# A change to a kernel

A Trainium2 kernel in raw Bass. Each change is traced through the code before it is run; then its result is given, and at the end why.

## The inputs

From the reference program:

~~~python
D_MODEL = 1024
BATCH = 1
SEQ = 512
DEPTH = 2
GRID_W = 64
CTX_LEN = 256
EPS = 1e-6
F32 = jnp.float32
HEAD_DIM = 64
GROUP_W = D_MODEL // 2
D_FF = 256 * ((8 * D_MODEL // 3 + 255) // 256)
N_MOD = 9
NA_HEADS = GROUP_W // HEAD_DIM
NA_WIN_R = 8
NA_WIN_C = 16
NA_QBLK = 16
NA_STRIP = NA_QBLK + NA_WIN_C
SSD_HEADS = GROUP_W // HEAD_DIM
SSD_P = HEAD_DIM
SSD_GROUPS = 2
SSD_STATE = 128
SSD_CONV = 4
SSD_CHUNK = 128
SSD_CONV_CH = GROUP_W + 2 * SSD_GROUPS * SSD_STATE
LRU_W = GROUP_W
LRU_BLOCKS = LRU_W // HEAD_DIM
LRU_BS = LRU_W // LRU_BLOCKS
LRU_CONV = 4
LRU_C = 8.0
DIFF_HEADS = GROUP_W // (2 * HEAD_DIM)
DIFF_QBLK = 128
ROPE_BASE = 10000.0
AB_SPLITS = (GROUP_W, GROUP_W, GROUP_W, GROUP_W, SSD_CONV_CH, 2 * SSD_HEADS)
AB_IN = sum(AB_SPLITS)
CD_SPLITS = (LRU_W, LRU_W, GROUP_W, GROUP_W, GROUP_W)
CD_IN = sum(CD_SPLITS)
kernel_name = 'hybrid_na_ssd_rglru_diffattn_prefix_dit'
~~~

The reference program's inputs, by name, type and shape:

~~~text
x: float32 [1, 512, 1024]
c: float32 [1, 1024]
ctx: float32 [1, 256, 1024]
c_ctx: float32 [1024]
w_mod: float32 [2, 1024, 9216]
b_mod: float32 [2, 9216]
norm_g: float32 [2, 3, 1024]
ffn_w1: float32 [2, 2, 1024, 2816]
ffn_w3: float32 [2, 2, 1024, 2816]
ffn_w2: float32 [2, 2, 2816, 1024]
ab_w_in: float32 [1, 1024, 3088]
ab_w_out: float32 [1, 1024, 1024]
na_q_g: float32 [1, 64]
na_k_g: float32 [1, 64]
na_rpb: float32 [1, 8, 15, 31]
ssd_conv_w: float32 [1, 4, 1024]
ssd_conv_b: float32 [1, 1024]
ssd_dt_bias: float32 [1, 2, 8]
ssd_a_log: float32 [1, 2, 8]
ssd_d: float32 [1, 8]
ssd_norm_g: float32 [1, 512]
cd_w_in: float32 [1, 1024, 2560]
cd_w_out: float32 [1, 1024, 1024]
lru_conv_w: float32 [1, 4, 512]
lru_conv_b: float32 [1, 512]
lru_wa: float32 [1, 2, 8, 64, 64]
lru_ba: float32 [1, 2, 512]
lru_wx: float32 [1, 2, 8, 64, 64]
lru_bx: float32 [1, 2, 512]
lru_lambda: float32 [1, 2, 512]
diff_q_g: float32 [1, 64]
diff_k_g: float32 [1, 64]
diff_lambda: float32 [1, 4, 64]
diff_subln_g: float32 [1, 128]
~~~

## The kernel

This version passes the check below. Parts that the changes do not touch are left out, as marked.

~~~python
from contextlib import ExitStack
import numpy as np
import concourse.bass as bass
import concourse.mybir as mybir
from concourse.alu_op_type import AluOpType as ALU
F32 = mybir.dt.float32
F32R = mybir.dt.float32r
ACT = mybir.ActivationFunctionType
AX = mybir.AxisListType
P = 128
D = 1024
NLAT, NCTX = 512, 256
T = NLAT + NCTX
KC = D // P
DFF = 2816
FC = DFF // P
FH = FC // 2
NMT = 9 * KC
# ... lines 19 to 21 left out
LT = NLAT // P
GRID_W, ROWS = 64, 8
SEGS = ((0, NLAT, 0), (NLAT, T, 1))
# ... lines 25 to 30 stand in the diff
RPB_RUN = 7 * RPB_ROW + 32 + 16
RPB_LEN = RPB_PAD + 8 * RPB_HEAD + 48
LAM_INIT = 0.8 - 0.6 * float(np.exp(-0.3))
# ... lines 34 to 36 left out
UP, DOWN = 2 * FH, KC
# ... lines 38 to 52 left out
NPAR = _c
CCOL = {n: (i * P, (i + 1) * P) for i, n in enumerate(("ident", "ones", "blk", "trif", "trib", "swap"))}
NCON = 6 * P
def build(nc, dr, upto=99):
    ctx = ExitStack()
    with ctx:
        arena0 = 2048
        def at(name, shape, word, dt=F32):
            return nc.alloc_sbuf_tensor_at(name, shape, dt, offset=arena0 + 4 * word)
        w = 0
        x = at("x", [P, KC, T], w); w += KC * T
        XH = w
# ... lines 65 to 67 left out
        H = w
# ... lines 69 to 72 left out
        raw = [at(f"raw{s}", [P, FH * P], w + s * FH * P) for s in range(2)]; w += 2 * FH * P
# ... lines 74 to 84 left out
        con = at("con", [P, NCON], w); w += NCON
        par = at("par", [P, NPAR], w); w += (NPAR + 7) // 8 * 8
        M = at("M", [P, 2 * NMT, 2], w); w += 4 * NMT
        modA = at("modA", [P, 6, KC, 2], w); w += 6 * KC * 2
        modG = at("modG", [P, 6, KC, 2], w); w += 6 * KC * 2
        sc = at("sc", [P, KC, 2], w); w += 2 * KC
        eps = at("eps", [P, 1], w); w += 8
        mcol = at("mcol", [P, 3, 2], w); w += 8
        FREE = w
        LIMIT = (229368 - arena0) // 4
        def cst(n):
# ... lines 96 to 102 stand in the diff
        kq = at("kq", [P, 8, T], w); w += 8 * T
        zs = at("zs", [P, 4, T], w); w += 4 * T
        cv = at("cv", [P, 8, T], w); w += 8 * T
        dtT = at("dtT", [16, T], H + 8 * T)
        VT0 = w
        vT = at("vT", [P, 4, T], w); w += 4 * T
        assert w <= MR + 3 * D
# ... lines 110 to 112 left out
        vsa = at("vsa", [P, 6, 512], XH + 4 * T)
# ... lines 114 to 173 left out
        G = [ctx.enter_context(nc.psum_tensor(f"G{s}", [P, 1024], F32)) for s in range(2)]
        NP = ctx.enter_context(nc.psum_tensor("NP", [P, 1024], F32))
        B67 = ctx.enter_context(nc.psum_tensor("B67", [P, 1024], F32))
# ... lines 177 to 188 stand in the diff
        scb0_landed, scb0_ready, scb_landed, scb_ready = (sem("scb0_landed"), sem("scb0_ready"), sem("scb_landed"),
                                                          sem("scb_ready"))
        sc_ready, eps_set, prep_done = sem("sc_ready"), sem("eps_set"), sem("prep_done")
        sq_done, ssq_acc, norm_sum, norm_ln, rstd_ready = (sem("sq_done"), sem("ssq_acc"), sem("norm_sum"),
                                                           sem("norm_ln"), sem("rstd_ready"))
        v_ready, aff_done, xn_hi, xn_ready = sem("v_ready"), sem("aff_done"), sem("xn_hi"), sem("xn_ready")
# ... lines 195 to 197 left out
        coef = small("coef", [P, 8, 8])
# ... lines 199 to 207 left out
        wdt_landed, wdt_hi, wdt_lo, dt_mm, dt_copied, dt_turned, dt_abs, dt_exp, dt_set, dve_chain = (
            sem(n) for n in ("wdt_landed", "wdt_hi", "wdt_lo", "dt_mm", "dt_copied", "dt_turned", "dt_abs", "dt_exp", "dt_set", "dve_chain"))
        qg_set, kq_sq, kq_sum, kq_ln, kq_rs, kq_done = (sem(n) for n in ("qg_set", "kq_sq", "kq_sum", "kq_ln", "kq_rs", "kq_done"))
# ... lines 211 to 219 stand in the diff
                             "st_mm", "hm_set", "h_set"))
        r_mm, d_ready, l_ready, e_ready, m_ready, xdt_ready, y_mm, y_read, gz_done = (
# ... lines 222 to 234 stand in the diff
        SCHED = []
        for p_ in range(5):
            if p_ < 4:
# ... lines 238 to 248 left out
        NU = 40
        def strip(ap, n, width, c0):
            return ap.rearrange("p (r w) -> p r w", w=GRID_W)[:, :, c0:c0 + width]
        def vtile(g):
# ... lines 253 to 258 stand in the diff
            def load(t, slot, n, src, nk):
                if not (isinstance(t, int) and t < 2):
                    sp.wait_ge(lo_done, t - 1)
                sp.dma_start(raw[slot][:, 0:nk * P], src).then_inc(raw_landed[slot], 16)
            def load_tiles(base, count, dram, nk, row0=0):
                with sp.Fori(0, count // 2) as i:
                    for s in range(2):
                        src = dram[bass.ds(i * 2 + (row0 + s), 1)].rearrange("a p n -> (a p) n")
                        if base == 0:
                            sp.wait_ge(lo_done, i * 2 + (s + 1))
                            src = dram[bass.ds(i * 2 + (row0 + s + 2), 1)].rearrange("a p n -> (a p) n")
                            sp.dma_start(raw[s][:, 0:nk * P], src).then_inc(raw_landed[s], 16)
                        else:
                            load(i * 2 + (base + s), s, None, src, nk)
            def load_ffn(f, base):
                for h in range(2):
                    b = base + h * (UP + DOWN)
                    r = (f * 2 + h) * UP
                    if b == 0:
                        load_tiles(0, UP - 2, dr["w13"], KC, r)
# ... lines 279 to 298 stand in the diff
                load_tiles(AB, AB_IN_T, dr["abin"], KC)
                sp.wait_ge(kq_done, 8)
                for r in range(ROWS):
                    base = dr["rpb"]
                    src = bass.AP(tensor=base.tensor, offset=RPB_PAD + (7 - r) * RPB_ROW - 1,
                                  ap=[[RPB_LEN, 16], [RPB_HEAD, 8], [1, RPB_RUN]])
                    sp.dma_start(rb[16 * r:16 * r + 16, :, :], src).then_inc(rb_landed, 16)
                sp.wait_ge(cv_ready, 8)
                sp.dma_start(namask[:], dr["mask"]).then_inc(mask_landed, 16)
                load_tiles(ABO, AB_OUT_T, dr["about"], KC)
# ... lines 309 to 313 left out
            if upto >= 3:
                load_tiles(CD, 2, dr["cdin"], KC)
                sp.wait_ge(psum_free[0], CD // 2)
                sp.wait_ge(psum_free[1], CD // 2)
                sp.dma_start(rope[:], dr["rope"]).then_inc(rope_landed, 16)
                load_tiles(CD + 2, CD_IN_T - 2, dr["cdin"], KC, 2)
                sp.wait_ge(kq_done, 16)
                sp.dma_start(lruw[:].rearrange("p a n -> p (a n)"), dr["lruw"]).then_inc(lruw_landed, 16)
                load_tiles(CDO, CD_OUT_T, dr["cdout"], KC)
                load_ffn(3, BASE["ffn3"])
            for s in range(2):
                sp.wait_ge(psum_free[s], fin // 2)
            sp.dma_start(dr["out"], x[:, :, 0:NLAT] if upto >= 3 else x[:]).then_inc(out_stored, 16)
            sp.wait_ge(out_stored, 16)
        @block.tensor
        def _(pe):
# ... lines 330 to 349 left out
            def ffn(f, n, base, segs):
                for h in range(2):
# ... lines 352 to 357 left out
                    def pair(i):
                        for s in range(2):
                            gemm(i * 2 + (b + s), s, i + b // 2, KC, xh, xl, segs, xn if s == 0 else None)
# ... lines 361 to 368 left out
            def ab_in_pe():
                b = AB
                for c in range(AB_IN_T):
# ... lines 372 to 381 left out
                    if c == 10:
                        pe.wait_ge(wdt_lo, 1)
                        for k in range(KC):
                            wk = slice(16 * k, 16 * k + 16)
# ... lines 386 to 395 left out
            def na_pe():
# ... lines 397 to 399 left out
                for g in range(10):
# ... lines 401 to 405 left out
                    for c in range(4):
                        src = (vst[g % 2][:, P * c:P * c + P] if g < 8
# ... lines 408 to 477 left out
            def ssd_pe():
                pe.wait_ge(cv_ready, 8)
                for q in range(9):
# ... lines 481 to 484 left out
                    for c in range(4):
                        tt = q if q < 6 else 2 * (q - 6) + c // 2
                        src = cv[:, c if q < 6 else 4 + c % 2, P * tt:P * tt + P]
# ... lines 488 to 510 left out
                def prep_y(u):
                    tt, g, st = u // 2, u % 2, u % 2
# ... lines 513 to 530 left out
                def y(u):
                    tt, g, st = u // 2, u % 2, u % 2
# ... lines 533 to 577 left out
            def cd_in_pe():
                for c in range(CD_IN_T):
# ... lines 580 to 600 left out
                    if 0 <= i < 8:
# ... lines 602 to 606 left out
                        src = k2[:, i, 0:NLAT] if i < 4 else q2[:, i - 4, :]
                        pe.matmul((B6, B7)[i % 2], cst("swap"), src, start=True, stop=True).then_inc(rope_mm, 1)
            def cd_mid_pe():
# ... lines 610 to 637 left out
                def turn(a):
                    pe.wait_ge(w_done, a + 1)
                    if a:
                        pe.wait_ge(wt_ready, a)
                    for k in range(NT):
                        mm = pe.transpose(NP[:, P * k:P * k + P], wb[a % 2][:, P * k:P * k + P], cst("ident"))
                    mm.then_inc(tr2_done, 1)
                def values(a):
                    pe.wait_ge(wt_ready, a + 1)
# ... lines 647 to 652 left out
                    mm.then_inc(pv2_done, 1)
# ... lines 654 to 670 left out
            def cd_out_pe():
                def ready(k):
                    if k == 0:
                        pe.wait_ge(cd_cat, 4)
# ... lines 675 to 677 left out
                    gemm(CDO + c, c % 2, (CDO + c) // 2, KC, xh, xl, LSEG, ready if c == 0 else None)
            def cd_pe():
                cd_in_pe()
# ... lines 681 to 695 stand in the diff
                ab_pe()
            if upto >= 2:
                norm(2, SEGS)
# ... lines 699 to 711 left out
        def _(act):
            def split_hi(t, slot, n, nk):
                act.wait_ge(raw_landed[slot], n * 16 + 16)
                if not (isinstance(t, int) and t < 2):
                    act.wait_ge(mm_done, t - 1)
                act.activation(wh[slot][:, 0:nk * P], raw[slot][:, 0:nk * P], ACT.Copy).then_inc(hi_done, 1)
# ... lines 718 to 729 left out
            def load_scb(n):
                act.dma_start(scb[:], dr["ccb"]).then_inc(scb_landed, 16)
                act.wait_ge(scb_landed, 16 * n)
                act.activation(scb[:], scb[:], ACT.Silu).then_inc(scb_ready, 1)
            def up(b, hb, look, mods, ns):
                def pair(i, nk, mods=None, more=False):
                    split_hi(i * 2 + (b + 2), 0, i + (b // 2 + 1), nk)
                    act.wait_ge(mm_done, i * 2 + (b + 1))
                    if not (isinstance(i, int) and i == 0 and b == 0):
                        act.wait_ge(psum_free[1], i + b // 2)
                    act.activation(g1s[:, 0:ns], G[0][:, 0:ns], ACT.Silu).then_inc(psum_free[0], 1)
                    split_hi(i * 2 + (b + 3), 1, i + (b // 2 + 1), nk)
                    act.wait_ge(psum_free[1], i + (b // 2 + 1))
                    act.activation(hh[:, bass.ds(i, 1), 0:ns].rearrange("p a n -> p (a n)"), hf[:, 0:ns],
                                   ACT.Copy).then_inc(h_hi, 1)
                    if mods is not None:
                        sum_mods(i + mods)
                        if more:
                            load_mods(i + (mods + 1))
# ... lines 749 to 837 left out
            def na_act():
# ... lines 839 to 841 left out
                def expo(u):
# ... lines 843 to 845 left out
                    st = nst[:, u % 4, :]
# ... lines 847 to 860 left out
                def out_hi(gi):
                    act.wait_ge(ot_done, gi + 1)
                    src = (B6, B7)[gi % 2].rearrange("p (c t) -> p c t", c=4)
# ... lines 864 to 874 left out
            def ssd_act():
# ... lines 876 to 882 left out
                for u in range(12):
                    st = u % 2
                    act.wait_ge(d_ready, 8 * (u + 1))
                    for d in range(2):
                        act.activation(sL[st][d][:], sL[st][d][:], ACT.Exp).then_inc(l_ready, 1)
# ... lines 888 to 905 left out
            def cd_in_act():
# ... lines 907 to 914 left out
                def add_bias(i):
                    act.wait_ge(conv_done, 8 + i + 1)
                    for a, e, o in ((0, NLAT, 0), (NLAT, T, 3)):
                        ins = act.activation(xc[:, i, a:e], cb[i % 2][:, a + o:e + o], ACT.Identity,
                                             bias=pr("lcb")[:, i:i + 1])
                    ins.then_inc(cv_ready, 1)
                for c in range(CD_IN_T):
# ... lines 922 to 930 stand in the diff
                            act.wait_ge(v2_done, tt + 1)
                            act.activation(vtok[:, tt, :], (B6, B7)[tt % 2], ACT.Copy).then_inc(v2_ready, 1)
                    if 4 <= c < 12:
# ... lines 934 to 946 left out
                    if 12 <= c < 16:
# ... lines 948 to 952 left out
                        act.activation(pad[i % 2][:, 517:517 + NCTX], G[s][:, NLAT:T], ACT.Copy).then_inc(psum_free[s], 1)
# ... lines 954 to 957 left out
                    if c >= 16:
                        act.wait_ge(mm_done, t + 1)
                        act.activation(gate[:, c - 16, :], G[s][:, 0:NLAT], ACT.Gelu_apprx_tanh).then_inc(psum_free[s], 1)
            def cd_mid_act():
                act.wait_ge(coef_set, 1)
                def gates(p_):
                    for d in range(2):
                        for g, (dst, bias) in enumerate(((lR, "lba"), (lI, "lbx"))):
                            act.wait_ge(gate_mm, 4 * p_ + 2 * d + g + 1)
                            if p_:
                                act.wait_ge(lru_h, p_)
# ... lines 969 to 981 left out
                def hi(p_):
                    act.wait_ge(lru_o, p_ + 1)
                    act.activation(xh[:, p_, 0:NLAT], hsum[:, p_, :], ACT.Copy).then_inc(lru_hi, 1)
                def att(a):
                    if a < NA2:
                        for s in range(2):
                            act.wait_ge(max2_ready, 2 * a + s + 1)
                            if a >= 2:
                                act.wait_ge(w_done, a - 1)
                            act.activation(pb[a % 2][s][:], G[s][:, 0:T], ACT.Exp, bias=st2[:, a % 4, s:s + 1],
                                           accum_out=st2[:, a % 4, 2 + s:3 + s]).then_inc(p2_ready, 1)
                    if 2 <= a <= NA2 + 1:
                        act.wait_ge(tr2_done, a - 1)
                        if a >= 4:
                            act.wait_ge(pv2_done, a - 3)
                        act.activation(wtb[a % 2][:], NP[:, 0:T], ACT.Copy).then_inc(wt_ready, 1)
# ... lines 998 to 1019 left out
                for qt in range(4):
                    act.wait_ge(ov_ready, qt + 1)
                    act.activation(xh[:, 4:8, P * qt:P * qt + P], ovb[qt % 2][:].rearrange("p (h t) -> p h t", h=4), ACT.Copy
# ... lines 1023 to 1029 stand in the diff
                square(j, 0, x[:, j, :], T)
            split_hi(0, 0, 0, KC)
            split_hi(1, 1, 0, KC)
# ... lines 1033 to 1058 left out
        def _(dve):
            def split_lo(t, slot, nk):
                dve.wait_ge(hi_done, t + 1)
                dve.tensor_tensor(wl[slot][:, 0:nk * P], raw[slot][:, 0:nk * P],
                                  wh[slot][:, 0:nk * P].bitcast(F32), ALU.subtract).then_inc(lo_done, 1)
            def dot(tile, s, scv, out):
                return dve.scalar_tensor_tensor(B67[:], tile, 1.0, scv[:, s, :], ALU.mult, ALU.mult, accum_out=out)
            def dot_mods(it, mods_first):
# ... lines 1067 to 1070 left out
                for j in range(3):
                    if j or not (isinstance(it, int) and it == 0):
                        dve.wait_ge(mod_dot, it * 3 + j)
                    dot(mraw[:, j, :], 0, scb, mcol[:, j, 0:1]).then_inc(mod_dot, 1)
            def set_mods(it):
                dve.wait_ge(mod_sum, it * 3 + 3)
                c0 = it * 3 + 24
                dve.tensor_tensor(M[:, bass.ds(c0, 3), :], mcol[:],
                                  pr("bmod")[:, bass.ds(c0, 3)].unsqueeze(2).to_broadcast([P, 3, 2]),
                                  ALU.add).then_inc(mod_set, 1)
            def up(b, hb, look, mods, ns):
                def pair(i, nk):
                    split_lo(i * 2 + (b + 2), 0, nk)
                    if mods is not None and nk == KC:
                        dot_mods(i + mods, mods < 20)
                    dve.wait_ge(mm_done, i * 2 + (b + 2))
                    dve.wait_ge(psum_free[0], i + (b // 2 + 1))
                    if not (isinstance(i, int) and i == 0 and hb == 0):
                        dve.wait_ge(h_ready, i + hb)
                    dve.tensor_tensor(hf[:, 0:ns], g1s[:, 0:ns], G[1][:, 0:ns], ALU.mult).then_inc(psum_free[1], 1)
                    split_lo(i * 2 + (b + 3), 1, nk)
                    dve.wait_ge(h_hi, i + (hb + 1))
                    hs = [t_[:, bass.ds(i, 1), 0:ns].rearrange("p a n -> p (a n)") for t_ in (hl, hh)]
                    dve.tensor_tensor(hs[0], hf[:, 0:ns], hs[1].bitcast(F32), ALU.subtract).then_inc(h_ready, 1)
# ... lines 1095 to 1102 stand in the diff
                for i in range(DOWN // 2):
                    for s in range(2):
                        t = d + 2 * i + s
                        dve.wait_ge(mm_done, t + 1)
                        for a, b, c in segs:
                            j = 2 * i + s
                            ins = dve.scalar_tensor_tensor(x[:, j, a:b], G[s][:, a:b], modG[:, n, j, c:c + 1],
                                                           x[:, j, a:b], ALU.mult, ALU.add)
                        ins.then_inc(psum_free[s], 1)
                        nk = look if i == DOWN // 2 - 1 else same
                        if nk:
                            split_lo(t + 2, s, nk)
            def prep(n, it):
                dve.wait_ge(mod_set, it)
                c0 = (n // 3) * NMT + 3 * KC * (n % 3)
# ... lines 1118 to 1126 stand in the diff
                def rest(j):
                    dve.wait_ge(xn_hi, 8 * n + j + 1)
                    dve.tensor_tensor(xl[:, j, 0:ns], yn[j % 2][:, 0:ns], xh[:, j, 0:ns].bitcast(F32),
                                      ALU.subtract).then_inc(xn_ready, 1)
                for j in range(KC):
# ... lines 1132 to 1134 left out
                    for a, b, c in segs:
                        ins = dve.tensor_scalar(yn[j % 2][:, a:b], vn[j % 2][:, a:b], modA[:, n, j, c:c + 1],
                                                M[:, c0 + j, c:c + 1], ALU.mult, ALU.add)
# ... lines 1138 to 1141 left out
            def ffn(f, n, base, look, mods, segs):
                for h in range(2):
                    b = base + h * (UP + DOWN)
                    up(b, (2 * f + h) * FH, FH, None if mods is None else mods + 10 * h, segs[-1][1])
                    down(b + UP, KC if h == 0 else look, FH, n, segs)
# ... lines 1147 to 1151 left out
            def log1p_exp(e, den, s_, s2, p_):
                chain(dve.tensor_scalar(den, e, 2.0, None, ALU.add))
                chain(dve.reciprocal(den, den))
                chain(dve.tensor_tensor(s_, e, den, ALU.mult))
                chain(dve.tensor_tensor(s2, s_, s_, ALU.mult))
                chain(dve.tensor_scalar(p_, s2, 1.0 / 19, None, ALU.mult))
                for q in (17, 15, 13, 11, 9, 7, 5, 3):
# ... lines 1159 to 1165 stand in the diff
                    dve.wait_ge(kq_rs, i + 1)
                    dve.scalar_tensor_tensor(kq[:, i, :], kq[:, i, :], qg8[:, i // 4:i // 4 + 1], rstd[:],
                                             ALU.mult, ALU.mult).then_inc(kq_done, 1)
                def conv(i):
# ... lines 1170 to 1173 left out
                    src, dst = pad[i % 2], cb[i % 2]
                    for k in range(4):
                        tap = pr("scw")[:, 4 * i + k:4 * i + k + 1]
                        if k == 0:
                            ins = dve.tensor_scalar(dst[:], src[:, 0:771], tap, None, ALU.mult)
# ... lines 1179 to 1184 left out
                for c in range(AB_IN_T):
                    t, s = AB + c, c % 2
                    if c < 12:
                        dve.wait_ge(mm_done, t + 1)
                        dst = vT[:, c, :] if c < 4 else kq[:, c - 4, :]
                        if c < 8:
                            dve.tensor_copy(dst, G[s][:, 0:T]).then_inc(psum_free[s], 1)
                        else:
                            dve.tensor_copy(dst[:, 0:NLAT].rearrange("p (n r c) -> p n r c", n=4, c=16),
                                            G[s][:, 0:NLAT].rearrange("p (r n c) -> p n r c", n=4, c=16))
                            dve.tensor_copy(dst[:, NLAT:T], G[s][:, NLAT:T]).then_inc(psum_free[s], 1)
# ... lines 1196 to 1224 left out
            def na_dve():
# ... lines 1226 to 1229 left out
                for g in range(8):
                    if g >= 2:
                        dve.wait_ge(vt_done, g - 1)
# ... lines 1233 to 1235 left out
                def biased_max(u):
                    dve.wait_ge(s_done, u + 1)
                    st, bank = nst[:, u % 4, :], G[0][:, 512 * (u % 2):512 * (u % 2) + 512]
                    if u == 0:
                        dve.wait_ge(vs_ready, 10)
                    if u < 32:
                        dve.wait_ge(bm_ready, u + 1)
                        if u >= 2:
                            dve.wait_ge(p_ready, u - 1)
                        dve.tensor_tensor(nsS[u % 2][:], bank, bm[u % 2][:], ALU.add).then_inc(na_biased, 1)
                        dve.wait_ge(na_biased, u + 1)
                        dve.tensor_reduce(st[:, 0:1], nsS[u % 2][:], AX.X, ALU.max, negate=True).then_inc(nmax_ready, 1)
                    else:
                        dve.tensor_reduce(st[:, 0:2], bank.rearrange("p (w k) -> p w k", w=2), AX.X, ALU.max, negate=True
                                          ).then_inc(nmax_ready, 1)
                def scale_out(u):
# ... lines 1252 to 1259 stand in the diff
                    for w_ in range(nw):
                        o = NP[:, 512 * (u % 2) + 64 * w_:512 * (u % 2) + 64 * w_ + 64]
                        ins = dve.tensor_scalar(onorm[(u // 8 + w_) % 2][:, 64 * h:64 * h + 64], o, st[:, 4 + w_:5 + w_], None,
                                                ALU.mult)
                    ins.then_inc(o_read, 1)
                def out_lo(gi):
                    dve.wait_ge(cat_hi, gi + 1)
                    src = (B6, B7)[gi % 2].rearrange("p (c t) -> p c t", c=4)
                    if gi < 4:
                        for c in range(4):
                            ins = dve.tensor_tensor(cat_view(xl, gi)[:, c], src[:, c].rearrange("p (r w) -> p r w", w=16),
# ... lines 1271 to 1283 left out
            def ssd_dve():
# ... lines 1285 to 1309 left out
                def decays(u):
                    tt, g, st = u // 2, u % 2, u % 2
# ... lines 1312 to 1323 left out
                def weights(u):
                    tt, g, st = u // 2, u % 2, u % 2
                    v3 = lambda ap: ap.rearrange("p (h i) -> p h i", h=4)
                    dve.wait_ge(cb_set, 2 * (u + 1))
                    for d in range(2):
                        dve.wait_ge(l_ready, 2 * u + d + 1)
                        dve.tensor_tensor(v3(sL[st][d][:]), v3(sL[st][d][:]),
                                          cbm[st][d][:].unsqueeze(1).to_broadcast([P, 4, P]), ALU.mult).then_inc(m_ready, 1)
# ... lines 1332 to 1351 left out
                for c in range(5):
                    if c < 4:
# ... lines 1354 to 1356 left out
                        dve.scalar_tensor_tensor(vg[c % 2][:], gy[:, c, :], pr("ssdg")[:, c:c + 1], rsg[:], ALU.mult, ALU.mult
                                                 ).then_inc(vg_ready, 1)
                    if c >= 1:
                        dve.wait_ge(gcat_hi, c)
                        dve.tensor_tensor(xl[:, 3 + c, :], vg[(c - 1) % 2][:], xh[:, 3 + c, :].bitcast(F32), ALU.subtract
# ... lines 1362 to 1368 stand in the diff
                                             accum_out=dl[:, q:q + 1]).then_inc(dl_set, 1)
                chain(dve.tensor_scalar(qg2[:, 1:2], pr("dqg"), HD ** -0.5, None, ALU.mult))
                chain(dve.tensor_copy(qg2[:, 0:1], pr("dkg")))
                dve.tensor_scalar(dg[:, 0:1], pr("subg"), 1.0 - LAM_INIT, None, ALU.mult).then_inc(dg_set, 1)
# ... lines 1373 to 1377 left out
                def rotate(i):
                    dve.wait_ge(rope_mm, i + 1)
                    dve.wait_ge(rope_landed, 16)
# ... lines 1381 to 1386 left out
                    dve.tensor_tensor(ap, t1b[i % 2][:], t2b[:], ALU.add).then_inc(rope_done, 1)
                def conv(i):
# ... lines 1389 to 1392 left out
                    src, dst = pad[i % 2], cb[i % 2]
# ... lines 1394 to 1403 left out
                for c in range(CD_IN_T):
                    t, s = CD + c, c % 2
                    if c < 12:
                        dve.wait_ge(mm_done, t + 1)
                        if c < 8:
                            dve.tensor_copy(vT2[:, c, :] if c < 4 else k2[:, c - 4, :], G[s][:, 0:T]).then_inc(psum_free[s], 1)
# ... lines 1410 to 1432 left out
            def cd_mid_dve():
                def comp(p_):
                    for d in range(2):
# ... lines 1436 to 1438 left out
                        dve.scalar_tensor_tensor(lR[d][:], lX[d][:], 1.0, lR[d][:], ALU.add, ALU.mult).then_inc(lru_m, 1)
                def scan(p_):
                    for d in range(2):
# ... lines 1442 to 1444 left out
                        if d == 0:
# ... lines 1446 to 1448 left out
                            dve.tensor_tensor_scan(hsum[:, p_, :], A_[:, 0:NLAT], B_[:, 0:NLAT], X_[:, T - 1:T],
                                                   ALU.mult, ALU.add).then_inc(scan_l, 1)
                        else:
                            dve.tensor_tensor_scan(X_[:, T - 1:NLAT - 1:-1], A_[:, T - 1:NLAT - 1:-1],
                                                   B_[:, T - 1:NLAT - 1:-1], 0.0, ALU.mult, ALU.add).then_inc(scan_c, 1)
                            dve.wait_ge(scan_c, e + 1)
                            dve.tensor_tensor_scan(X_[:, NLAT - 1::-1], A_[:, NLAT - 1::-1], B_[:, NLAT - 1::-1],
                                                   X_[:, NLAT:NLAT + 1], ALU.mult, ALU.add).then_inc(scan_l, 1)
                    dve.wait_ge(scan_l, 2 * p_ + 2)
                    dve.tensor_tensor(hsum[:, p_, :], hsum[:, p_, :], lX[1][:, 0:NLAT], ALU.add).then_inc(lru_h, 1)
                def gated(p_):
                    dve.wait_ge(lru_h, p_ + 1)
                    dve.tensor_tensor(hsum[:, p_, :], hsum[:, p_, :], gate[:, p_, :], ALU.mult).then_inc(lru_o, 1)
                def lo(p_):
                    dve.wait_ge(lru_hi, p_ + 1)
                    dve.tensor_tensor(xl[:, p_, 0:NLAT], hsum[:, p_, :], xh[:, p_, 0:NLAT].bitcast(F32), ALU.subtract
                                      ).then_inc(cd_cat, 1)
                def att(a):
                    if a >= 4:
                        b = a - 4
                        dve.wait_ge(pv2_done, b + 1)
                        dve.tensor_scalar(onq[b // 4][:, P * (b % 4):P * (b % 4) + P], (B6, B7)[b % 2][:, 0:P],
                                          st2[:, b % 4, 4:5], None, ALU.mult).then_inc(on_done, 1)
                    if a < NA2:
                        for s in range(2):
                            dve.wait_ge(s2_done, 2 * a + s + 1)
                            dve.tensor_reduce(st2[:, a % 4, s:s + 1], G[s][:, 0:T], AX.X, ALU.max, negate=True
                                              ).then_inc(max2_ready, 1)
                    if 1 <= a <= NA2:
                        b = a - 1
                        st = st2[:, b % 4, :]
# ... lines 1480 to 1490 stand in the diff
                                                 ).then_inc(w_done, 1)
                dve.wait_ge(dlam_set, 1)
# ... lines 1493 to 1503 left out
                dve.wait_ge(dg_set, 1)
# ... lines 1505 to 1508 left out
                for qt in range(5):
# ... lines 1510 to 1514 left out
                    if qt:
                        q = qt - 1
                        dve.wait_ge(oq_hi, qt)
# ... lines 1518 to 1542 stand in the diff
            if upto >= 1:
                prep(1, 20)
                norm(1, SEGS)
# ... lines 1546 to 1566 left out
        def _(pool):
# ... lines 1568 to 1589 left out
            def ab_pool():
# ... lines 1591 to 1593 left out
                for u in range(32):
                    n, h = u // 8, u % 8
                    if u >= 2:
                        pool.wait_ge(na_biased, u - 1)
# ... lines 1598 to 1615 left out
                for u in range(12):
                    tt, g, st = u // 2, u % 2, u % 2
# ... lines 1618 to 1621 left out
                    for d in range(2):
                        pool.tensor_tensor(xdt[st][d][:].rearrange("p (h q) -> p h q", q=64),
# ... lines 1624 to 1627 left out
                        gate(tt - 1)
                gate(5)
            def cd_pool():
# ... lines 1631 to 1637 stand in the diff
                    pool.tensor_tensor(t1b[i % 2][:], src, rope[:, 0, :], ALU.mult).then_inc(t1_ready, 1)
                for p_ in range(4):
                    for d in range(2):
# ... lines 1641 to 1664 left out
def host_arrays(a):
    f = np.float32
    def tiles(w_, cols=None):
        k, n = w_.shape
        return np.ascontiguousarray(w_.reshape(k // P, P, n // P, P).transpose(2, 1, 0, 3)).reshape(n // P, P, k)
    def vec(v):
        return np.asarray(v).reshape(-1, P).T
    out = {}
# ... lines 1673 to 1680 stand in the diff
        for h in range(2):
            t1, t3 = tiles(a["ffn_w1"][i, h]), tiles(a["ffn_w3"][i, h])
            w13.append(np.stack([t1, t3], 1).reshape(2 * FC, P, D))
            for q in range(2):
                w2.append(tiles(a["ffn_w2"][i, h][q * FH * P:(q + 1) * FH * P]))
    out["w13"], out["w2"] = np.concatenate(w13), np.concatenate(w2)
    abw, gw = a["ab_w_in"][0], 512
    order = [(2 * gw, 3 * gw), (gw, 2 * gw), (0, gw), (4 * gw, 6 * gw), (3 * gw, 4 * gw)]
    out["abin"] = np.concatenate([tiles(abw[:, p:q]) for p, q in order])
    out["wdt"] = np.ascontiguousarray(abw[:, 6 * gw:].reshape(KC, P, 16).transpose(1, 0, 2)).reshape(P, KC * 16)
    out["about"] = tiles(a["ab_w_out"][0])
# ... lines 1692 to 1707 left out
    par = {
# ... lines 1709 to 1725 left out
    con = {"ident": np.eye(P, dtype=f), "ones": np.ones((P, P), f),
# ... lines 1727 to 1732 left out
    pair = (i % 64) // 2
# ... lines 1734 to 1743 left out
def kernel(**inputs):
# ... lines 1745 to 1748 left out
    dr = {k: nc.dram_tensor("in_" + k, v.shape, F32, kind="ExternalInput").ap() for k, v in arrays.items()}
    dr["out"] = nc.dram_tensor("out_t", (P, KC, NLAT), F32, kind="ExternalOutput").ap()
# ... lines 1751 to 1754 left out
~~~

## The check

Each version is built for the chip and then run in the instruction-level simulator with its race detector on. The run must end, and the outputs must be finite and agree with the reference within bounds. A version can fail by a data race, a semaphore race, a deadlock, NaN or inf, wrong values, a read of memory that it has not written, or a refusal by the build. The simulator fills memory that was never written with NaN and refuses most reads of bytes that still belong to an earlier tile.

## Change 1, to the kernel above

~~~diff
--- before.py
+++ after.py
@@ -25,6 +25,9 @@
 LSEG = ((0, NLAT, 0),)
 STRIP0 = (0, 8, 24, 32)
 STRIP_OFF = (0, 8, 8, 16)
+PE_MINI = (1, 3, 5, 7, 9, 11, 13)
+DVE_MINI = (0, 2, 4, 6, 8, 10, 12, 14, 15)
+MINI_GROUPS = ((0, 1, 2), (3, 4, 5, 6), (7, 8, 9, 10), (11, 12, 13), (14, 15))
 RPB_PAD = 32
 RPB_ROW = 31
 RPB_HEAD = 15 * 31
@@ -96,7 +99,8 @@
             return con[:, CCOL[n][0]:CCOL[n][1]]
         def pr(n):
             return par[:, PCOL[n][0]:PCOL[n][1]]
-        mini = [at(f"mini{s}", [P, 4, D], H + s * 4 * D) for s in range(4)]
+        mini = [at(f"mini{j}", [P, D], XH + j * D) for j in range(2 * KC)]
+        gmini = [at(f"gmini{s}", [P, 4, D], H + 4 * D + s * 8 * D) for s in range(2)]
         scb0 = at("scb0", [P, 2, D], MR)
         scb = at("scb", [P, 2, D], SQ)
         w = H
@@ -177,12 +181,13 @@
         B6, B7 = B67[:, 0:512], B67[:, 512:1024]
         def sem(name):
             return ctx.enter_context(nc.semaphore(name))
-        con_landed, x_landed, out_stored = sem("con_landed"), sem("x_landed"), sem("out_stored")
+        par_landed, con_landed, x_landed, out_stored = sem("par_landed"), sem("con_landed"), sem("x_landed"), sem("out_stored")
         raw_landed = [sem("raw_landed0"), sem("raw_landed1")]
         hi_done, lo_done, mm_done = sem("hi_done"), sem("lo_done"), sem("mm_done")
         psum_free = [sem("psum_free0"), sem("psum_free1")]
         h_hi, h_ready = sem("h_hi"), sem("h_ready")
-        mini_landed = [sem(f"mini_landed{s}") for s in range(4)]
+        mini_landed = [sem(f"mini_landed{q}") for q in range(len(MINI_GROUPS))]
+        gmini_landed, gate_prep = sem("gmini_landed"), sem("gate_prep")
         mini_mm, mini_dot, mini_set = sem("mini_mm"), sem("mini_dot"), sem("mini_set")
         mod_landed, mod_dot, mod_prod, mod_sum, mod_set = (sem("mod_landed"), sem("mod_dot"), sem("mod_prod"),
                                                            sem("mod_sum"), sem("mod_set"))
@@ -211,9 +216,9 @@
         pad_zero, conv_tap, conv_done, cv_ready = (sem(n) for n in ("pad_zero", "conv_tap", "conv_done", "cv_ready"))
         rb_landed, mask_landed, bm_zero, bm_ready = (sem(n) for n in ("rb_landed", "mask_landed", "bm_zero", "bm_ready"))
         vst_ready = sem("vst_ready")
-        vt_done, vs_ready, s_done, na_biased, nmax_ready, p_ready, tr_done, pt_ready, pv_done, rinv_ready, o_read = (
+        vt_done, vs_ready, s_done, na_biased, nmax_ready, p_ready, tr_done, pt_ready, pv_done, inv_ready, o_read = (
             sem(n) for n in ("vt_done", "vs_ready", "s_done", "na_biased", "nmax_ready", "p_ready", "tr_done", "pt_ready",
-                             "pv_done", "rinv_ready", "o_read"))
+                             "pv_done", "inv_ready", "o_read"))
         ot_done, cat_hi, na_cat = sem("ot_done"), sem("cat_hi"), sem("na_cat")
         tk_done, tk_ready, acs_mm, acs_set, tm_set, dend_set, dw_set, xw_ready, st_mm, hm_set, h_set = (
             sem(n) for n in ("tk_done", "tk_ready", "acs_mm", "acs_set", "tm_set", "dend_set", "dw_set", "xw_ready",
@@ -222,13 +227,13 @@
             sem(n) for n in ("r_mm", "d_ready", "l_ready", "e_ready", "m_ready", "xdt_ready", "y_mm", "y_read", "gz_done"))
         cb_set, gsq_done, gn_sum, gn_ln, gn_rs, vg_ready, gcat_hi, ssd_cat = (
             sem(n) for n in ("cb_set", "gsq_done", "gn_sum", "gn_ln", "gn_rs", "vg_ready", "gcat_hi", "ssd_cat"))
-        names = ("rope_landed lruw_landed coef_abs coef_exp coef_set dl_set dl_exp dlam_set dg_set v2_done v2_ready rope_mm "
+        names = ("rope_landed lruw_landed coef_exp coef_set dl_set dl_exp dlam_set dg_set v2_done v2_ready rope_mm "
                  "t1_ready t2_set rope_done gate_mm gate_sig lru_a lru_t lru_a2 lru_m lru_ix lru_q lru_b scan_c scan_l "
-                 "lru_h lru_o lru_hi cd_cat s2_done max2_ready p2_ready rinv2 w_done tr2_done wt_ready pv2_done "
+                 "lru_h lru_o lru_hi cd_cat s2_done max2_ready p2_ready w_done tr2_done wt_ready pv2_done "
                  "ss_ready ss_ln rr_ready onr_done on_done oq_done ov_ready oq_hi cd_cat2")
-        (rope_landed, lruw_landed, coef_abs, coef_exp, coef_set, dl_set, dl_exp, dlam_set, dg_set, v2_done, v2_ready, rope_mm,
+        (rope_landed, lruw_landed, coef_exp, coef_set, dl_set, dl_exp, dlam_set, dg_set, v2_done, v2_ready, rope_mm,
          t1_ready, t2_set, rope_done, gate_mm, gate_sig, lru_a, lru_t, lru_a2, lru_m, lru_ix, lru_q, lru_b, scan_c, scan_l,
-         lru_h, lru_o, lru_hi, cd_cat, s2_done, max2_ready, p2_ready, rinv2, w_done, tr2_done, wt_ready, pv2_done,
+         lru_h, lru_o, lru_hi, cd_cat, s2_done, max2_ready, p2_ready, w_done, tr2_done, wt_ready, pv2_done,
          ss_ready, ss_ln, rr_ready, onr_done, on_done, oq_done, ov_ready, oq_hi, cd_cat2) = (sem(n) for n in names.split())
         CD, CDO = BASE["cd_in"], BASE["cd_out"]
         NA2 = 16
@@ -253,6 +258,8 @@
             return vsa[:, g, :] if g < 6 else vsb[:, g - 6, :]
         def heads(col, n, width):
             return col.unsqueeze(2).to_broadcast([P, n, width])
+        def group(j):
+            return [j in g for g in MINI_GROUPS].index(True)
         block = ctx.enter_context(nc.Block())
         @block.sync
         def _(sp):
@@ -279,20 +286,20 @@
                     else:
                         load_tiles(b, UP, dr["w13"], KC, r)
                     load_tiles(b + UP, DOWN, dr["w2"], FH, (f * 2 + h) * DOWN)
-            sp.dma_start(par[:], dr["par"]).then_inc(con_landed, 16)
-            sp.dma_start(con[:], dr["con"]).then_inc(con_landed, 16)
+            sp.dma_start(par[:], dr["par"]).then_inc(par_landed, 16)
             sp.dma_start(scb0[:], dr["ccb"]).then_inc(scb0_landed, 16)
             sp.dma_start(x[:], dr["x"]).then_inc(x_landed, 16)
+            for j in range(2 * KC):
+                src = dr["wmk"][PE_MINI.index(j)] if j in PE_MINI else dr["wmn"][j]
+                sp.dma_start(mini[j][:], src).then_inc(mini_landed[group(j)], 16)
+                if j == KC:
+                    sp.dma_start(con[:], dr["con"]).then_inc(con_landed, 16)
+                if j in (10, 12):
+                    s = j // 2 - 5
+                    sp.dma_start(raw[s][:, 0:D], dr["w13"][s]).then_inc(raw_landed[s], 16)
+            for s in range(2):
+                sp.dma_start(gmini[s][:], dr["wmn"][16 + 4 * s:20 + 4 * s].rearrange("t p n -> p t n")).then_inc(gmini_landed, 16)
             sp.dma_start(wdt[:], dr["wdt"]).then_inc(wdt_landed, 16)
-            for s in range(2):
-                sp.dma_start(raw[s][:, 0:D], dr["w13"][s]).then_inc(raw_landed[s], 16)
-            for b in range(6):
-                if b == 4:
-                    sp.wait_ge(mini_mm, 1)
-                if b == 5:
-                    sp.wait_ge(mini_dot, 8)
-                src = dr["wmk"][2 * b:2 * b + 4] if b % 2 == 0 else dr["wmn"][4 * b:4 * b + 4]
-                sp.dma_start(mini[b % 4][:], src.rearrange("t p n -> p t n")).then_inc(mini_landed[b % 4], 16)
             load_ffn(0, BASE["ffn0"])
             fin = BASE["ffn0"] + FFN_T
             if upto >= 1:
@@ -681,15 +688,13 @@
                 cd_mid_pe()
                 cd_out_pe()
             pe.wait_ge(sc_ready, 1)
-            for b in (0, 2, 4):
-                pe.wait_ge(mini_landed[b % 4], 16 * (b // 4 + 1))
-                for j in range(4):
-                    for k in range(KC):
-                        c0 = 2 * (4 * b + j)
-                        mm = pe.matmul(G[0][:, c0:c0 + 2], mini[b % 4][:, j, k * P:(k + 1) * P], sc[:, k, :],
-                                       start=(k == 0), stop=(k == KC - 1))
-                mm.then_inc(mini_mm, 1)
-            pe.wait_ge(con_landed, 32)
+            for j in PE_MINI:
+                pe.wait_ge(mini_landed[group(j)], 16 * len(MINI_GROUPS[group(j)]))
+                for k in range(KC):
+                    mm = pe.matmul(G[0][:, 2 * j:2 * j + 2], mini[j][:, k * P:(k + 1) * P], sc[:, k, :],
+                                   start=(k == 0), stop=(k == KC - 1))
+            mm.then_inc(mini_mm, 1)
+            pe.wait_ge(con_landed, 16)
             norm(0, SEGS)
             ffn(0, 0, BASE["ffn0"], SEGS)
             if upto >= 1:
@@ -922,9 +927,9 @@
                     t, s = CD + c, c % 2
                     split_hi(t + 2, s, (t + 2) // 2, KC)
                     if c == 2:
-                        act.wait_ge(coef_abs, 1)
+                        act.wait_ge(dl_set, 1)
                         act.activation(coef[:, 1, :], coef[:, 0, :], ACT.Exp, scale=-1.0).then_inc(coef_exp, 1)
-                        act.wait_ge(dl_set, 2)
+                        act.wait_ge(dl_set, 3)
                         act.activation(dl[:, 2:4], dl[:, 0:2], ACT.Exp).then_inc(dl_exp, 1)
                     if 4 <= c < 7:
                         for tt in (2 * c - 8, 2 * c - 7):
@@ -1023,7 +1028,7 @@
                                    ).then_inc(oq_hi, 1)
             act.wait_ge(scb0_landed, 16)
             act.activation(scb0[:], scb0[:], ACT.Silu).then_inc(scb0_ready, 1)
-            act.wait_ge(con_landed, 32)
+            act.wait_ge(par_landed, 16)
             act.activation(sc[:].rearrange("p k s -> p (k s)"), pr("cc"), ACT.Silu).then_inc(sc_ready, 1)
             act.wait_ge(x_landed, 16)
             for j in range(KC):
@@ -1095,8 +1100,10 @@
                     if mods is not None and nk == KC:
                         set_mods(i + mods)
                 if b == 0:
-                    pair(0, KC)
-                with dve.Fori(int(b == 0), FH - 1) as i:
+                    for i in range(4):
+                        pair(i, KC)
+                        gate_dots(i)
+                with dve.Fori(4 * (b == 0), FH - 1) as i:
                     pair(i, KC)
                 pair(FH - 1, look)
             def down(d, look, same, n, segs):
@@ -1118,9 +1125,30 @@
                 g = pr("normg")[:, 8 * n:8 * n + 8].unsqueeze(2).to_broadcast([P, KC, 2])
                 dve.scalar_tensor_tensor(modA[:, n], M[:, c0 + KC:c0 + 2 * KC, :], 1.0, g, ALU.add, ALU.mult
                                          ).then_inc(prep_done, 1)
+                if n:
+                    gate_of(n)
+                    dve.wait_ge(gate_prep, n + 1)
+                dve.wait_ge(prep_done, n + 1)
+            def gate_of(n):
+                c0 = (n // 3) * NMT + 3 * KC * (n % 3)
                 dve.tensor_scalar(modG[:, n], M[:, c0 + 2 * KC:c0 + 3 * KC, :], 1.0 if n % 3 == 1 else 0.5, None,
-                                  ALU.mult).then_inc(prep_done, 1)
-                dve.wait_ge(prep_done, 2 * (n + 1))
+                                  ALU.mult).then_inc(gate_prep, 1)
+            def gate_dots(i):
+                n0 = 2 * len(DVE_MINI)
+                if i == 0:
+                    dve.wait_ge(gmini_landed, 32)
+                dve.wait_ge(mod_dot, 3 * (i + 1))
+                for q in (2 * i, 2 * i + 1):
+                    for s in range(2):
+                        dve.wait_ge(mini_dot, n0 + 2 * q + s)
+                        dot(gmini[q // 4][:, q % 4, :], s, scb, M[:, 16 + q, s:s + 1]).then_inc(mini_dot, 1)
+                dve.wait_ge(mini_dot, n0 + 4 * i + 4)
+                if i == 3:
+                    dve.tensor_tensor(M[:, 16:24, :], M[:, 16:24, :], pr("bmod")[:, 16:24].unsqueeze(2).to_broadcast([P, KC, 2]),
+                                      ALU.add).then_inc(mini_set, 1)
+                    dve.wait_ge(mini_set, 4)
+                    gate_of(0)
+                    dve.wait_ge(gate_prep, 1)
             def norm(n, segs):
                 ns = segs[-1][1]
                 c0 = (n // 3) * NMT + 3 * KC * (n % 3)
@@ -1159,7 +1187,7 @@
                     chain(dve.scalar_tensor_tensor(p_, p_, 1.0 / q, s2, ALU.add, ALU.mult))
                 chain(dve.scalar_tensor_tensor(p_, p_, 1.0, s_, ALU.add, ALU.mult))
             def ab_in_dve():
-                dve.wait_ge(con_landed, 32)
+                dve.wait_ge(con_landed, 16)
                 dve.tensor_scalar(qg8[:, 1:2], pr("naqg"), HD ** -0.5, None, ALU.mult).then_inc(qg_set, 1)
                 dve.tensor_copy(qg8[:, 0:1], pr("nakg")).then_inc(qg_set, 1)
                 def kq_norm(i):
@@ -1252,8 +1280,8 @@
                     h, st = u % 8, nst[:, u % 4, :]
                     nw = 1 if u < 32 else 2
                     dve.wait_ge(p_ready, u + 1)
-                    dve.reciprocal(st[:, 4:4 + nw], st[:, 2:2 + nw]).then_inc(rinv_ready, 1)
-                    dve.wait_ge(rinv_ready, u + 1)
+                    dve.reciprocal(st[:, 4:4 + nw], st[:, 2:2 + nw]).then_inc(inv_ready, 1)
+                    dve.wait_ge(inv_ready, u + 1)
                     dve.wait_ge(pv_done, u + 1)
                     if h == 0 and u // 8 >= 2:
                         dve.wait_ge(ot_done, min(u // 8 - 1, 4) if u < 32 else 4)
@@ -1362,7 +1390,7 @@
                                           ).then_inc(ssd_cat, 1)
             def cd_in_dve():
                 chain(dve.tensor_scalar(coef[:, 5, :], pr("lam"), -1.0, None, ALU.mult))
-                dve.tensor_tensor(coef[:, 0, :], coef[:, 5, :], pr("lam"), ALU.max).then_inc(coef_abs, 1)
+                dve.tensor_tensor(coef[:, 0, :], coef[:, 5, :], pr("lam"), ALU.max).then_inc(dl_set, 1)
                 for q in range(2):
                     dve.scalar_tensor_tensor(t1b[q][:, 0:64], pr("dlam")[:, 128 * q:128 * q + 64], 1.0,
                                              pr("dlam")[:, 128 * q + 64:128 * q + 128], ALU.mult, ALU.mult,
@@ -1480,11 +1508,11 @@
                         dve.wait_ge(p2_ready, 2 * b + 2)
                         if b >= 4:
                             dve.wait_ge(on_done, b - 3)
-                        dve.reciprocal(st[:, 4:6], st[:, 2:4]).then_inc(rinv2, 1)
-                        dve.wait_ge(rinv2, 2 * b + 1)
+                        dve.reciprocal(st[:, 4:6], st[:, 2:4]).then_inc(inv_ready, 1)
+                        dve.wait_ge(inv_ready, NU + 2 * b + 1)
                         dve.scalar_tensor_tensor(st[:, 6:7], st[:, 5:6], dl[:, 5:6], st[:, 2:3], ALU.mult, ALU.mult
-                                                 ).then_inc(rinv2, 1)
-                        dve.wait_ge(rinv2, 2 * b + 2)
+                                                 ).then_inc(inv_ready, 1)
+                        dve.wait_ge(inv_ready, NU + 2 * b + 2)
                         if b >= 2:
                             dve.wait_ge(tr2_done, b - 1)
                         dve.scalar_tensor_tensor(wb[b % 2][:], pb[b % 2][1][:], st[:, 6:7], pb[b % 2][0][:], ALU.mult, ALU.add
@@ -1518,25 +1546,24 @@
                         dve.tensor_tensor(xl[:, 4:8, P * q:P * q + P], ovb[q % 2][:].rearrange("p (h t) -> p h t", h=4),
                                           xh[:, 4:8, P * q:P * q + P].bitcast(F32), ALU.subtract).then_inc(cd_cat2, 1)
             dve.memset(eps[:], EPS).then_inc(eps_set, 1)
-            dve.wait_ge(con_landed, 32)
-            split_lo(0, 0, KC)
-            split_lo(1, 1, KC)
             dve.wait_ge(scb0_ready, 1)
-            for q, b in enumerate((1, 3, 5)):
-                dve.wait_ge(mini_landed[b % 4], 16 * (b // 4 + 1))
-                for j in range(4):
-                    for s in range(2):
-                        if q + j + s:
-                            dve.wait_ge(mini_dot, 8 * q + 2 * j + s)
-                        dot(mini[b % 4][:, j, :], s, scb0, M[:, 4 * b + j, s:s + 1]).then_inc(mini_dot, 1)
-            dve.wait_ge(mini_mm, 3)
-            dve.wait_ge(mini_dot, 24)
-            for b in range(6):
-                src = M[:, 4 * b:4 * b + 4, :] if b % 2 else G[0][:, 8 * b:8 * b + 8].rearrange("p (t s) -> p t s", s=2)
-                dve.tensor_tensor(M[:, 4 * b:4 * b + 4, :], src,
-                                  pr("bmod")[:, 4 * b:4 * b + 4].unsqueeze(2).to_broadcast([P, 4, 2]), ALU.add
+            for q, j in enumerate(DVE_MINI):
+                dve.wait_ge(mini_landed[group(j)], 16 * len(MINI_GROUPS[group(j)]))
+                for s in range(2):
+                    if q + s:
+                        dve.wait_ge(mini_dot, 2 * q + s)
+                    dot(mini[j][:], s, scb0, M[:, j, s:s + 1]).then_inc(mini_dot, 1)
+                if q in (6, 7):
+                    split_lo(q - 6, q - 6, KC)
+            dve.wait_ge(par_landed, 16)
+            dve.wait_ge(mini_mm, 1)
+            dve.wait_ge(mini_dot, 2 * len(DVE_MINI))
+            pairs = G[0][:, 0:4 * KC].rearrange("p (t s) -> p t s", s=2)
+            for js, src in ((slice(1, 14, 2), pairs), (slice(0, 15, 2), M), (slice(15, 16), M)):
+                n_ = len(range(16)[js])
+                dve.tensor_tensor(M[:, js, :], src[:, js, :], pr("bmod")[:, js].unsqueeze(2).to_broadcast([P, n_, 2]), ALU.add
                                   ).then_inc(mini_set, 1)
-            dve.wait_ge(mini_set, 6)
+            dve.wait_ge(mini_set, 3)
             prep(0, 0)
             norm(0, SEGS)
             ffn(0, 0, BASE["ffn0"], KC if upto >= 1 else 0, 0, SEGS)
@@ -1631,7 +1658,7 @@
                 pool.wait_ge(rope_landed, 16)
                 for i in range(8):
                     pool.wait_ge(kq_done, 8 + i + 1)
-                    pool.wait_ge(dl_set, 2)
+                    pool.wait_ge(dl_set, 3)
                     if i >= 2:
                         pool.wait_ge(rope_done, i - 1)
                     src = k2[:, i, 0:NLAT] if i < 4 else q2[:, i - 4, :]
@@ -1673,8 +1700,7 @@
     xt = np.concatenate([a["x"][0], a["ctx"][0]], axis=0).T
     out["x"] = np.ascontiguousarray(xt.reshape(KC, P, T).transpose(1, 0, 2))
     out["wmn"] = np.stack([a["w_mod"][i].T.reshape(NMT, P, D) for i in range(2)]).reshape(2 * NMT, P, D)
-    wk = tiles(a["w_mod"][0][:, 0:24 * P]).reshape(6, 4, P, D)
-    out["wmk"] = wk[0::2].reshape(12, P, D)
+    out["wmk"] = tiles(a["w_mod"][0][:, 0:16 * P])[list(PE_MINI)]
     out["ccb"] = np.broadcast_to(np.stack([a["c"][0], a["c_ctx"]])[None], (P, 2, D))
     w13, w2 = [], []
     for i in range(2):
~~~

### Trace

1. The hunks, in order.
- Constants: PE_MINI, DVE_MINI and MINI_GROUPS divide tiles 0..15.
- Allocation: `mini` becomes sixteen [P,D] tiles from XH. `gmini` is two [P,4,D] tiles at H+4D and H+12D.
- Semaphores: `par_landed`, `gmini_landed` and `gate_prep` are new, and `mini_landed` has five. `rinv_ready` and `rinv2` merge into `inv_ready`; `coef_abs` merges into `dl_set`. `group(j)` is added.
- SP preamble: new load order, no waits.
- PE: seven mini tiles into G[0]; `con_landed` 16.
- ACT: `dl_set` 1 and 3; `par_landed` for sc.
- DVE up/prep: `gate_dots`, `gate_of`, four unrolled pairs.
- DVE: ab_in `con_landed`, na and att `inv_ready`, cd_in `dl_set`, main mini loop.
- Pool: `dl_set` 3. Host: `wmk` has 7 tiles.

2. Constants. PE_MINI is the odds 1..13 (7). DVE_MINI is the evens 0..14 plus 15 (9). Together they cover 0..15 once. Group sizes are 3, 4, 4, 3, 2, covering 0..15. Every waiter asks for `16 * len(...)`, the full total of its group, so no partial DMA count is trusted. The Trainium skill's DMA page says only the full count means that data has landed; this wait obeys that.

3. Addresses. xh and xl each hold KC*T = 8*768 = 6144 words, so they fill 12288 = 12D from XH. Sixteen minis take 16D = 16384 words and end at H+4D. gmini[0] is H+4096..8192 and gmini[1] is H+12288..16384. The old minis used H..H+16D, so the end stays inside known room. Lines 65 to 84 are left out; the exact place of the norm temporaries is not visible.

4. Is a mini tile overwritten before it is read? xh and xl are next written in norm(0). Its DVE affine step comes after `dve.wait_ge(mini_mm, 1)` and `dve.wait_ge(mini_dot, 2 * len(DVE_MINI))`, and xl is written only after `xn_hi`. mini[12..15] lie on hh rows, which need a gemm of the normalised input. Both are later than the waits.

5. Is gmini overwritten before `gate_dots`? hh row i starts at H+768i and hl row i at H+8448+768i, with FH = 11 rows each. Pairs 0..3 reach H+3072 and H+11520. Row 4 ends at 3840 and 12288; row 5 covers 3840..4608 and 12288..13056, the first overlap with each gmini.
ACT writes hh row 5 only after `act.wait_ge(psum_free[1], i + (b // 2 + 1))` = 6. DVE gives that sixth increment after gate_dots(3), which has itself waited `mini_dot` at 18+16 = 34. DVE writes hl row 5 later still. The gap in the layout fits exactly.

6. gate_dots counts. n0 = 18. For i=0: q=0,1, waits 18, 19, 20, 21, then 22. For i=2: q=4,5, waits 26..29, then 30. For i=3: q=6,7, waits 30..33, then 34. gmini index q//4 is 0 for q<4, else 1. `gmini_landed` 32 is the total of two loads.
The junk output of each dot is B67. Before it, `dve.wait_ge(mod_dot, 3 * (i + 1))` is met by dot_mods(i), which makes three increments per trip. After it, the closing mini_dot wait orders the next dot_mods. `scb` has already been used by those dot_mods, so it is ready.

7. modG[0] and M[16:24]. Does anything read the gate columns early? prep(0) now reads M 8..15 for modA and norm reads M 0..7. The bias add on M 16..23 follows mini_dot 34 and makes `mini_set` 4, after 3 from the preamble. gate_of(0) gives `gate_prep` 1, which DVE waits for. down reads modG[:,0] after that. For n=1, gate_of gives 2 and the wait is n+1 = 2; prep_done is likewise 2. Counts agree as n rises by one each time. Another waiter on prep_done in left-out lines is not visible.

8. up with b==0: pairs 0..3 with Python ints, Fori from 4 to 10, then pair(10). That is 11 pairs. The other engines' loops index by absolute counts and are untouched. The int forms were already taken by pair(0) and pair(FH-1). For b != 0 the Fori starts at 0 as before.

9. PE minis. `mini[j][:, k*P:(k+1)*P]` with sc[:, k, :] goes to G[0] columns 2j..2j+1, each group running start to stop before the next opens. Clearing written bits does not clear data, per the Trainium skill's PSUM page, so earlier finished columns remain. The final mm increments mini_mm once; matmuls complete in program order, so 1 covers all seven. DVE then reads `pairs[:, 1:14:2, :]`: tiles 1,3..13, exactly the written ones. The other two adds read M 0,2..14 (8) and 15 (1), the ones the dots wrote. Each add has at most one PSUM input, legal for VectorE.

10. Host order: `tiles(...)[list(PE_MINI)]` is (7,P,D), and `PE_MINI.index(j)` maps to it. wmn[j] is [P,D]. gmini uses wmn 16..19 and 20..23, matching M column 16+q. Values agree.

11. Can the new preamble hang? SP has no wait before load_ffn. The raw loads go at j=10 (s=0) and j=12 (s=1). DVE calls split_lo(0) at q=6 and needs hi_done 1; ACT reaches split_hi after scb0, par, x and eight squares. Could a square need DVE? The former code also put split_lo(0) ahead of all norm work on DVE, so the squares cannot depend on DVE work later than it. PE minis need only DMA and sc_ready. No cycle appears in the printed lines.

12. par and con. DVE first reads par after `dve.wait_ge(par_landed, 16)`; split_lo and dot do not read it. ACT reads `pr("cc")` after par_landed. PE waits for con before norm. DVE waits con_landed 16 in ab_in. Hidden pool waits on con_landed cannot be checked.

13. Merged semaphores. `dl_set`: abs gives 1, the two dots give 2 and 3. Could ACT's wait for 1 be met by a dot instead? All three increments are on VectorE, whose queue the Trainium skill calls strict FIFO, with each op starting after the former drains, or at the least in order. The abs op precedes the two dots, so the first increment is the abs. Waits for 3 are totals.
`inv_ready`: NA makes one per unit, 40 in all; att b=0 waits 41 and 42, b=15 waits 71 and 72. All on DVE, each waited before the next.

14. Semaphore number: +3 new names, +1 mini_landed, -2 merged, net +2. Visible names come to 156, against the 256 on the core, of which some are reserved; whether the left-out lines add any is not visible.

15. Weighing. No printed line yields a fault. The riskiest new access is gmini living under hh/hl during pairs 0..3, closed by the row-5 arithmetic and `dve.wait_ge(mini_dot, n0 + 4 * i + 4)`. Remaining doubt lies in left-out placements of norm temporaries and hidden waits on renumbered semaphores. The forecast is a pass.

Verdict before the run: it passes the check (chance of passing: 80 in 100).

### Result

The version passed the check.

## Why change 1 passed

A near version failed with a semaphore race:

~~~text
SemaphoreRace: DVE (I-9595) waits for semaphore $113 mini_landed0 >= 48, which can be met by SP (I-217) (incremented it to 16), SP (I-218) (incremented it to 32), SP (I-219) (incremented it to 48) and also by SP (I-219) (incremented it to 48), SP (I-236) (incremented it to 64), SP (I-237) (incremented it to 80): on hardware the wait may pass after either.
~~~

From that version to this one (the hunks that bear on the fault; 4 others are left out):

~~~diff
--- before.py
+++ after.py
@@ -188,5 +188,5 @@
         h_hi, h_ready = sem("h_hi"), sem("h_ready")
         mini_landed = [sem(f"mini_landed{q}") for q in range(len(MINI_GROUPS))]
-        gate_prep = sem("gate_prep")
+        gmini_landed, gate_prep = sem("gmini_landed"), sem("gate_prep")
         mini_mm, mini_dot, mini_set = sem("mini_mm"), sem("mini_dot"), sem("mini_set")
         mod_landed, mod_dot, mod_prod, mod_sum, mod_set = (sem("mod_landed"), sem("mod_dot"), sem("mod_prod"),
@@ -299,5 +299,5 @@
                     sp.dma_start(raw[s][:, 0:D], dr["w13"][s]).then_inc(raw_landed[s], 16)
             for s in range(2):
-                sp.dma_start(gmini[s][:], dr["wmn"][16 + 4 * s:20 + 4 * s].rearrange("t p n -> p t n")).then_inc(mini_landed[0], 16)
+                sp.dma_start(gmini[s][:], dr["wmn"][16 + 4 * s:20 + 4 * s].rearrange("t p n -> p t n")).then_inc(gmini_landed, 16)
             sp.dma_start(wdt[:], dr["wdt"]).then_inc(wdt_landed, 16)
             load_ffn(0, BASE["ffn0"])
@@ -1137,5 +1137,5 @@
                 n0 = 2 * len(DVE_MINI)
                 if i == 0:
-                    dve.wait_ge(mini_landed[0], 16 * (len(MINI_GROUPS[0]) + 2))
+                    dve.wait_ge(gmini_landed, 32)
                 dve.wait_ge(mod_dot, 3 * (i + 1))
                 for q in (2 * i, 2 * i + 1):
~~~

The easiest place to break was the completion count for the two late `gmini` loads. The five mini groups are awaited by `16 * len(MINI_GROUPS[group(j)])`; group 0 holds tiles 0, 1, 2, so its wait is for 48. In the near version the `gmini` loads also incremented `mini_landed[0]`. SP issues them with no wait in between, so that semaphore could reach 80, and the message says that the wait for 48 "can be met by" I-217 to I-219 "and also by" I-219, I-236 and I-237. The last two fit the differing line, `.then_inc(mini_landed[0], 16)` in the loop over `gmini`.

Here those loads increment `gmini_landed`, and DVE asks for `dve.wait_ge(gmini_landed, 32)`. Five loads could add up to 80; now 48 is the whole total of group 0 and 32 the whole total of the two `gmini` loads, so each wait needs every increment. The rule comes from the message; the Trainium skill's DMA page gives its ground: a DMA's sixteen engines finish independently, and increments of a later DMA in flight on the same semaphore can fill the count of an earlier one.

Four other hunks that differ between the two versions are not printed; the message names only `mini_landed0`.

On a chip. No chip run of this version is shown, and a pass in the simulator leaves that open.

The trace in hindsight. Step 2 decided it, with "the full total of its group", and step 6 added "`gmini_landed` 32 is the total of two loads".

Step 13 is loose: "with each op starting after the former drains" overstates it; the Trainium skill's Vector page says that an instruction not held starts earlier. Its waits for 1 and 3 still hold in the simulator.

Step 11 says "SP has no wait before load_ffn", which the printed preamble bears out; its claim about the squares is an inference about left-out lines. Steps 3, 4, 5, 7, 12 and 14 also rest partly on lines left out; steps 4 and 5 state the places of the `hh` and `hl` rows as known, though the lines that allocate them are not printed. The pass settles in the simulator the doubts over norm temporaries, hidden waits and the semaphore number.

To carry over. When loads that nothing holds back are given a semaphore that earlier loads already count on, check that each wait asks for the whole total that can be in flight; a wait for part of it can be met by the wrong DMAs.
